# A change to a kernel

A Trainium2 kernel in raw Bass. Each change is traced through the code before it is run; then its result is given, and at the end why.

## The inputs

From the reference program:

~~~python
D_MODEL = 1024
BATCH = 1
SEQ = 512
DEPTH = 2
ROPE_THETA = 10000.0
QBLOCK = 128
NORM_EPS = 1e-6
NEG_INF = -1e30
MLA_HEADS = 8
MLA_Q_LORA = 384
MLA_KV_LORA = 256
MLA_NOPE = 64
MLA_ROPE = 32
MLA_V = 64
SWA_HEADS = 8
SWA_KV_HEADS = 2
SWA_HD = 64
SWA_WINDOW = 128
DIFF_HEADS = 4
DIFF_HD = 64
FOX_HEADS = 8
FOX_HD = 64
FORGET_BIAS_MEAN = 3.0
EVEN_WIDTH = MLA_HEADS * MLA_V + SWA_HEADS * SWA_HD
ODD_WIDTH = DIFF_HEADS * 2 * DIFF_HD + FOX_HEADS * FOX_HD
EVEN_SPLITS = [MLA_Q_LORA, MLA_KV_LORA, MLA_ROPE, SWA_HEADS * SWA_HD,
               SWA_KV_HEADS * SWA_HD, SWA_KV_HEADS * SWA_HD, EVEN_WIDTH]
ODD_SPLITS = [DIFF_HEADS * 2 * DIFF_HD, DIFF_HEADS * 2 * DIFF_HD, DIFF_HEADS * 2 * DIFF_HD,
              FOX_HEADS * FOX_HD, FOX_HEADS * FOX_HD, FOX_HEADS * FOX_HD, FOX_HEADS, ODD_WIDTH]
EVEN_IN = sum(EVEN_SPLITS)
ODD_IN = sum(ODD_SPLITS)
N_MIXERS = 2
CONV_WIDTH = 31
HGRN_HEADS = 8
HGRN_DK = D_MODEL // HGRN_HEADS
CHUNK = 64
D_FF = 4 * D_MODEL
def setup_inputs(seed=0):
    out = dict(first_inputs(seed))
    for name, value in second_inputs(seed + 1).items():
        if name != "x":
            out[name + "_2"] = value
    return out
def setup_inputs(seed=0):
    import zlib
    import numpy as np
    out = dict(_drawn_inputs(seed))
    spreads = {}
    factors = {'b_ada': 2.865,
     'g_pre': 4.902,
     'g_post': 6.233,
     'ev_q_norm': 8.0,
     'ev_kv_norm': 8.0,
     'ev_sinks': 8.0,
     'od_subln': 34.402,
     'norm1_g_2': 4.009,
     'ada_b_2': 2.728,
     'conv_dw_b_2': 21.962,
     'conv_ln_g_2': 5.139,
     'conv_ln_b_2': 43.147,
     'hgrn_lb_logits_2': 8.0,
     'hgrn_gn_g_2': 6.204,
     'norm2_g_2': 4.842}
    for name, (base, spread) in spreads.items():
        noise = np.random.default_rng([zlib.crc32(name.encode()), seed]).standard_normal(out[name].shape)
        drawn = base * np.exp(spread * noise) if base else spread * noise
        out[name] = __import__('jax').numpy.asarray(drawn.astype(out[name].dtype))
    for name, factor in factors.items():
        out[name] = (out[name] * factor).astype(out[name].dtype)
    return out
~~~

## The kernel

This version passes the check below. Parts that the changes do not touch are left out, as marked.

~~~python
import numpy as np
import concourse.bass as bass
from concourse import mybir
from contextlib import ExitStack
F32, F32R, BF16, U8 = mybir.dt.float32, mybir.dt.float32r, mybir.dt.bfloat16, mybir.dt.uint8
ALU, ACT, AX = mybir.AluOpType, mybir.ActivationFunctionType, mybir.AxisListType
P, S, D = 128, 512, 1024
C = D // P
NT = S // P
RING = 4
AHEAD = RING - 1
ADA_RING = 2
# ... lines 13 to 20 left out
    at, where = 0, {}
# ... lines 22 to 36 left out
        at, n = TABLES[name]
# ... lines 38 to 78 left out
        at, n = VECTORS[name]
# ... lines 80 to 99 left out
    ev, od, hg, ci = I["ev_w_in"][0], I["od_w_in"][0], I["hgrn_w_in_2"][0], I["conv_w_in_2"][0]
# ... lines 101 to 137 left out
class Signal:
    def __init__(self, sem):
        self.sem, self.total = sem, 0
    def take(self, n):
        m = Mark(self.sem, self.total)
        self.total += n
        return m
class Mark:
    def __init__(self, sem, base):
        self.sem, self.base = sem, base
    def at(self, k, less=0):
        return k + (self.base - less)
def build(nc, x_in, vec_in, tab_in, mask_in, w_in, ada_in, out, upto=99):
    ctx = ExitStack()
    with ctx:
        sems = {}
        free_places = {"evacuated_act": RING, "evacuated_dve": RING, "a_split": 2, "glu": 2}
        def signal(name):
            if name not in sems:
                sems[name] = Signal(ctx.enter_context(nc.semaphore(name)))
                sems[name].total = free_places.get(name, 0)
            return sems[name]
        def sb(name, shape, dt=F32):
            return ctx.enter_context(nc.sbuf_tensor(name, shape, dt))
        XT = sb("xT", [P, C, S])
        HH, HL = sb("h_hi", [P, C, S], F32R), sb("h_lo", [P, C, S], F32R)
        RAW = sb("w_raw", [P, RING, D])
        WH, WL = sb("w_hi", [P, RING, D], F32R), sb("w_lo", [P, RING, D], F32R)
        ADA = sb("ada_raw", [P, ADA_RING, D])
        VEC, TAB = sb("vectors", [P, NV]), sb("tables", [P, NTAB])
        MASKS = sb("level_masks", [P, 2, len(LEVELS), P], U8)
        MOD = sb("mod", [P, 24 + 24 + 48 + 48])
        COND = sb("cond", [P, 16])
        GAIN = sb("gains", [P, 64])
        BM = sb("masks_bf16", [P, 3, P], BF16)
        STAT = sb("stats", [P, 128])
# ... lines 174 to 177 left out
        def view(kb, shape, size=None):
            n = int(np.prod(shape))
            a = AR[:, int(kb * 256):int(kb * 256) + n]
            if len(shape) == 1:
                return a
            names = "abcd"[:len(shape)]
            return a.rearrange(f"p ({' '.join(names)}) -> p {' '.join(names)}", **{names[i]: shape[i] for i in range(len(shape))})
        bank = [ctx.enter_context(nc.psum_tensor(f"bank{i}", [P, S], F32)) for i in range(8)]
        proj_bank = bank[0:4]
        def vec(name, i=0, n=1):
            at, _ = VECTORS[name]
            return VEC[:, at + i:at + i + n]
# ... lines 190 to 199 left out
        w_lo_ready = ctx.enter_context(nc.semaphore("w_lo_ready"))
        tile_done = ctx.enter_context(nc.semaphore("tile_done"))
        ada_used = ctx.enter_context(nc.semaphore("ada_used"))
        out_sent = ctx.enter_context(nc.semaphore("out_sent"))
        class Own:
            def __init__(self, name):
                self.sem, self.n = ctx.enter_context(nc.semaphore(name)), 0
# ... lines 207 to 210 left out
        def split_hi(eng, slot, turn, n):
            eng.wait_ge(arrived[slot], 16 * turn + 16)
            eng.wait_ge(tile_done, n + 1)
            nc.scalar.activation(WH[:, slot, :], RAW[:, slot, :], ACT.Copy).then_inc(w_hi_ready, 1)
        def split_lo(eng, slot, n):
            eng.wait_ge(w_hi_ready, n + 1)
            nc.vector.tensor_tensor(WL[:, slot, :], RAW[:, slot, :], WH[:, slot, :].bitcast(F32), ALU.subtract).then_inc(w_lo_ready, 1)
# ... lines 218 to 229 left out
        class Project:
            def __init__(self, count, K, M, hi, lo, ready, evac, evac_engine="act", unrolled=False, rows=P, dve_work=None):
                self.n0, self.count, self.K, self.M, self.hi, self.lo = next_tile[0], count, K, M, hi, lo
                next_tile[0] += count
                self.dve_work = dve_work
                self.ready, self.evac, self.who, self.unrolled, self.rows = ready, evac, evac_engine, unrolled, rows
                self.free = signal("evacuated_" + evac_engine).take(count)
# ... lines 237 to 243 left out
            def pe(self, pe):
                for m, k in self.ready:
                    pe.wait_ge(m.sem, m.at(k))
                def body(n, t, slot, turn, j, half):
                    pe.wait_ge(w_lo_ready, n + 1 + RING)
                    pe.wait_ge(self.free.sem, self.free.at(t, less=RING - 1))
                    o = proj_bank[slot][0:self.M, :]
                    for k in range(self.K):
                        cols = slice(k * self.M, (k + 1) * self.M)
                        nc.tensor.matmul(o, WH[:, slot, cols], self.hi[:, k, :], start=(k == 0), stop=False)
                        nc.tensor.matmul(o, WH[:, slot, cols], self.lo[:, k, :], start=False, stop=False)
                        last = nc.tensor.matmul(o, WL[:, slot, cols], self.hi[:, k, :], start=False, stop=(k == self.K - 1))
                    last.then_inc(tile_done, 1)
                self.loop(pe, body)
            def act(self, act):
                def body(n, t, slot, turn, j, half):
                    ahead = (slot + AHEAD) % RING
                    if not isinstance(n, int) or n + AHEAD < N_TILES:
                        split_hi(act, ahead, turn + (1 if slot + AHEAD >= RING else 0), n + AHEAD)
                    if self.who == "act":
                        act.wait_ge(tile_done, n + 1 + RING)
                        self.evac(act, proj_bank[slot], t, j, half, self.free)
                self.loop(act, body)
            def dve(self, dve):
                def body(n, t, slot, turn, j, half):
                    if not isinstance(n, int) or n + AHEAD < N_TILES:
                        split_lo(dve, (slot + AHEAD) % RING, n + AHEAD)
                    if self.who == "dve":
                        dve.wait_ge(tile_done, n + 1 + RING)
                        self.evac(dve, proj_bank[slot], t, j, half, self.free)
# ... lines 274 to 279 stand in the diff
            return evac
        class Stage:
            def pe(self, e): pass
            def act(self, e): pass
            def dve(self, e): pass
        class FirstAda(Stage):
            def __init__(self):
                self.done, self.read = signal("ada_done").take(1), signal("mod_ready").take(1)
            def pe(self, pe):
                for t in range(ADA_FIRST):
                    if t % 4 == 0:
                        pe.wait_ge(first_ada[t // 4], 16)
                    for k in range(C):
                        last = nc.tensor.matmul(bank[5][:, t:t + 1], first_tiles[:, t, k * P:(k + 1) * P], COND[:, k:k + 1],
                                                start=(k == 0), stop=(k == C - 1))
                last.then_inc(self.done.sem, 1)
            def dve(self, dve):
                dve.wait_ge(self.done.sem, self.done.at(1))
                nc.vector.tensor_tensor(MOD[:, 0:ADA_FIRST], bank[5][:, 0:ADA_FIRST], vec("b_ada0", 0, ADA_FIRST), ALU.add).then_inc(self.read.sem, 1)
                dve.wait_ge(self.read.sem, self.read.at(1))
        first_tiles = view(0, (ADA_FIRST, D))
        def ada_tile(pe, a, column):
# ... lines 302 to 304 left out
            for k in range(C):
                last = nc.tensor.matmul(bank[3][:, column:column + 1], ADA[:, place % ADA_RING, k * P:(k + 1) * P], COND[:, cond + k:cond + k + 1],
                                        start=(k == 0), stop=(k == C - 1))
            last.then_inc(ada_used, 1)
        NS = 16
        def norm_scratch(kb):
            return view(kb, (2, S)), view(kb + 4, (2, S)), view(kb + 8, (2, S)), view(kb + 12, (S,)), view(kb + 14, (S,))
        class Norm(Stage):
            def __init__(self, src, n, gain, bias, hi, lo, at, scratch_kb=NS, ready=(), out=None, add=None, func=None, layer=False):
                self.src, self.n, self.gain, self.bias, self.hi, self.lo, self.at = src, n, gain, bias, hi, lo, at
                self.sq, self.t, self.h, self.rstd, self.mean = norm_scratch(scratch_kb)
                self.ready, self.out, self.addto, self.func, self.layer = ready, out, add, func, layer
                self.sq_ready, self.sq_used = signal("sq_ready").take(n), signal("sq_used").take(n + (n if layer else 0))
                self.std, self.t_ready = signal("std_ready").take(1), signal("normed").take(n)
                self.h_ready, self.split = signal("gained").take(0 if out else n), signal("h_split").take(0 if out else n)
                self.mean_ready = signal("mean_ready").take(1 if layer else 0)
                self.center = signal("centered").take(n if layer else 0)
            def pe(self, pe):
                for m, k in self.ready:
                    pe.wait_ge(m.sem, m.at(k))
                if self.layer:
                    for k in range(self.n):
                        last = nc.tensor.matmul(bank[6][:], ones, self.src[:, k, :], start=(k == 0), stop=(k == self.n - 1))
                        last.then_inc(self.sq_used.sem, 1)
# ... lines 329 to 395 left out
        def run(s):
            stages.append(s)
            return s
        class Do(Stage):
            def __init__(self, pe=None, act=None, dve=None):
                self._pe, self._act, self._dve = pe, act, dve
            def pe(self, e):
                if self._pe: self._pe(e)
            def act(self, e):
                if self._act: self._act(e)
            def dve(self, e):
                if self._dve: self._dve(e)
# ... lines 408 to 426 left out
        class Tokens(Stage):
            def __init__(self, items, ready=()):
                self.items, self.ready = items, ready
                self.done, self.copied = signal("v_transposed").take(len(items)), signal("v_copied").take(len(items))
            def pe(self, pe):
# ... lines 432 to 435 left out
                for i, (src, p0, w, dst) in enumerate(self.items):
# ... lines 437 to 439 left out
                    for t in range(NT):
                        last = nc.tensor.transpose(b[:, t * w:(t + 1) * w], src[:, t * P:(t + 1) * P], tab("ident", slice(p0, p0 + w), p0, w))
                    last.then_inc(self.done.sem, 1)
            def act(self, act):
                for i, (src, p0, w, dst) in enumerate(self.items):
                    act.wait_ge(self.done.sem, self.done.at(i + 1))
                    nc.scalar.activation(dst, bank[6 + i % 2][:, 0:NT * w].rearrange("p (t w) -> p t w", w=w), ACT.Copy).then_inc(self.copied.sem, 1)
        class Rope(Stage):
            def __init__(self, items, perm, cos, sin, t1, t2, ready=()):
                self.items, self.perm, self.cos, self.sin, self.t1, self.t2, self.ready = items, perm, cos, sin, t1, t2, ready
                self.rotated, self.roped = signal("rotated").take(len(items)), signal("roped").take(len(items))
# ... lines 451 to 458 left out
            def dve(self, dve):
                for m, k in self.ready:
                    dve.wait_ge(m.sem, m.at(k))
                for i, (z, rows) in enumerate(self.items):
                    dve_done(nc.vector.tensor_tensor(self.t1[rows, :], z, tab(self.cos, rows), ALU.mult))
                    dve.wait_ge(self.rotated.sem, self.rotated.at(i + 1))
                    dve_done(nc.vector.tensor_tensor(self.t2[rows, :], bank[4 + i % 2][rows, :], tab(self.sin, rows), ALU.mult))
                    dve.wait_ge(dve_done.sem, dve_done.n)
                    nc.vector.tensor_tensor(z, self.t1[rows, :], self.t2[rows, :], ALU.add).then_inc(self.roped.sem, 1)
                    dve.wait_ge(self.roped.sem, self.roped.at(i + 1))
        class Attention(Stage):
            def __init__(self, heads, scale, finish, e, pt, ready=(), window=False, sink=None, forget=None, lam=None, dv=64, ada=0):
                self.heads, self.scale, self.finish, self.E, self.PT = heads, scale, finish, e, pt
                self.ready, self.window, self.sink, self.forget, self.lam, self.dv = ready, window, sink, forget, lam, dv
                self.units = [(h, i) for h in range(len(heads)) for i in range(NT)]
                self.maps = len(heads[0][0])
                rows = len(self.units) * self.maps
                self.ada, self.rows, self.mod_ready = ada, rows, signal("mod_ready").take(1)
                self.per_out = 2 if dv == 64 else 1
                self.scored, self.max_ready = signal("scored").take(rows), signal("max_ready").take(rows)
                self.exp_ready, self.p_ready = signal("exp_ready").take(rows), signal("p_ready").take(len(self.units))
                self.turned, self.pt_ready = signal("turned").take(len(self.units)), signal("pt_ready").take(len(self.units))
                self.out_done = signal("out_done").take(len(self.units))
                self.out_read = signal("out_read").take(len(heads) // self.per_out)
            def keys(self, i):
                return range(i - 1 if self.window and i else 0, i + 1) if self.window else range(i + 1)
            def pe(self, pe):
# ... lines 486 to 489 left out
                for u in range(U + 2):
# ... lines 491 to 508 left out
                    if 1 <= u <= U:
# ... lines 510 to 515 left out
                        for a in range(n):
                            last = nc.tensor.transpose(bank[6][:, a * P:(a + 1) * P], self.E[:, (v * self.maps) % 4, a * P:(a + 1) * P], ident)
                        last.then_inc(self.turned.sem, 1)
                    if u >= 2:
# ... lines 520 to 527 left out
                        for a, j in enumerate(js):
                            last = nc.tensor.matmul(bank[7][p0:p0 + self.dv, i * P:(i + 1) * P], self.heads[h][1](j), self.PT[:, v % 2, a * P:(a + 1) * P],
                                                    start=(a == 0), stop=(a == len(js) - 1))
                        last.then_inc(self.out_done.sem, 1)
            def act(self, act):
                U = len(self.units)
                for u in range(U + 1):
                    if u < U:
                        h, i = self.units[u]
                        w = P * len(self.keys(i))
                        for m in range(self.maps):
# ... lines 539 to 542 left out
                            ins = nc.scalar.activation(self.E[:, r % 4, 0:w], bank[4 + r % 2][:, 0:w], ACT.Exp, bias=STAT[:, 8 + r % 4:9 + r % 4],
                                                       scale=self.scale, accum_out=STAT[:, 16 + r % 4:17 + r % 4])
# ... lines 545 to 558 left out
            def dve(self, dve):
# ... lines 560 to 567 left out
                for u in range(U + 3):
# ... lines 569 to 585 left out
                    if 1 <= u <= U:
# ... lines 587 to 589 left out
                        for m in range(self.maps):
# ... lines 591 to 598 left out
                            if m == 1:
                                dve_done(nc.vector.tensor_tensor(ri, ri, self.lam, ALU.mult))
                                dve.wait_ge(dve_done.sem, dve_done.n)
                                E1, E2 = self.E[:, (r - 1) % 4, 0:w], self.E[:, r % 4, 0:w]
# ... lines 603 to 628 left out
            def dve(d):
                nc.vector.tensor_tensor(GAIN[:, 8:16], MOD[:, 24 * l + 16:24 * l + 24], vec("g_post", 8 * l, 8), ALU.mult).then_inc(ready.sem, 1)
                d.wait_ge(ready.sem, ready.at(1))
            run(Do(None, None, dve))
        def mod_gain(l):
            at = 24 * l
            ready = signal("gains").take(1)
            def dve(d):
                nc.vector.scalar_tensor_tensor(GAIN[:, 0:8], MOD[:, at + 8:at + 16], 1.0, vec("g_pre", 8 * l, 8), ALU.add, ALU.mult).then_inc(ready.sem, 1)
                d.wait_ge(ready.sem, ready.at(1))
            def act(a):
                a.wait_ge(ready.sem, ready.at(1))
            run(Do(None, act, dve))
        def even_layer():
            run(FirstAda())
            mod_gain(0)
            n1 = run(Norm(XT, C, lambda k: GAIN[:, k:k + 1], lambda k: MOD[:, k:k + 1], HH, HL, 0))
            G, Q, KV, Z = view(0, (8, S)), view(16, (8, S)), view(32, (8, S)), view(48, (12, S))
            VM, VS = view(72, (NT, 8, 64)), view(80, (NT, P))
# ... lines 648 to 655 left out
            items = [(KV[64:128, h, :], 64, 64, VM[:, :, h, :]) for h in range(8)] + [(Z[:, 11, :], 0, P, VS)]
            tv = run(Tokens(items, ready=[(pk.free, 8)]))
# ... lines 658 to 675 left out
                                gated_finish(4, G, tmp, None), E, PT, ready=[(mla.out_read, 4)], window=True, sink=True, ada=48))
            gate_gain(0)
            Y = view(32, (8, S))
            yp = run(Project(8, C, P, HH, HL, [(swa.out_read, 4)], plain_evac(Y, 0)))
            np0 = run(Norm(Y, C, lambda k: GAIN[:, 8 + k:9 + k], None, None, None, 0, ready=[(yp.free, 8)],
                           out=lambda k: XT[:, k, :], add=lambda k: XT[:, k, :]))
# ... lines 682 to 691 stand in the diff
                for i in range(len(self.items)):
                    pe.wait_ge(self.squared.sem, self.squared.at(i + 1))
                    if i >= 2:
                        pe.wait_ge(self.rooted.sem, self.rooted.at(i - 1))
                    nc.tensor.matmul(bank[4 + i % 2][:], ones, self.sq[:, i % 2, :], start=True, stop=True).then_inc(self.summed.sem, 1)
            def act(self, act):
                for m, k in self.ready:
                    act.wait_ge(m.sem, m.at(k))
                for i, (src, gain, gate) in enumerate(self.items):
                    if i >= 2:
                        act.wait_ge(self.summed.sem, self.summed.at(i - 1))
                    nc.scalar.activation(self.sq[:, i % 2, :], src, ACT.Square).then_inc(self.squared.sem, 1)
                    act.wait_ge(self.summed.sem, self.summed.at(i + 1))
                    if i >= 2:
                        act.wait_ge(self.split.sem, self.split.at(i - 1))
                    nc.scalar.activation(self.r[:, i % 2, :], bank[4 + i % 2][:], ACT.Sqrt, bias=vec("eps"), scale=1.0 / P).then_inc(self.rooted.sem, 1)
            def dve(self, dve):
                for m, k in self.ready:
                    dve.wait_ge(m.sem, m.at(k))
                for i, (src, gain, gate) in enumerate(self.items):
                    dve.wait_ge(self.rooted.sem, self.rooted.at(i + 1))
                    r = self.r[:, i % 2, :]
                    dve_done(nc.vector.reciprocal(r, r))
# ... lines 715 to 726 stand in the diff
            mod_gain(1)
            n1 = run(Norm(XT, C, lambda k: GAIN[:, k:k + 1], lambda k: MOD[:, 24 + k:25 + k], HH, HL, 0, ready=[xready]))
            G, Z = view(0, (8, S)), view(16, (25, S))
            a1 = run(Project(25, C, P, HH, HL, [(n1.split, C)], plain_evac(Z, 0)))
            a2 = run(Project(8, C, P, HH, HL, [], plain_evac(G, 0, ACT.Silu)))
            DVT, FVT = view(66, (NT, 4 * P)), view(74, (NT, 4 * P))
            tv = run(Tokens([(Z[:, 17 + i, :], 0, P, (DVT if i < 4 else FVT)[:, :, (i % 4) * P:(i % 4 + 1) * P]) for i in range(8)], ready=[(a2.free, 8)]))
# ... lines 734 to 756 left out
            def forget_act(a):
# ... lines 758 to 760 left out
                nc.scalar.activation(NF, NF, ACT.Ln, bias=ones[0:8, 0:1], scale=1.0).then_inc(fa.sem, 1)
                a.wait_ge(fg.sem, fg.at(6))
                nc.scalar.activation(STAT[:, 42:44], STAT[:, 40:42], ACT.Exp).then_inc(fa.sem, 1)
# ... lines 764 to 775 left out
            hn = run(HeadNorm([(Z[:, h, :], vec("subln"), G[:, h, :]) for h in range(4)], HH, HL, 0, 50, 1.0 - lam_init, ready=[(fox.out_read, 4)]))
# ... lines 777 to 784 left out
            def dve(d):
                nc.vector.scalar_tensor_tensor(GAIN[:, 16:24], MOD[:, at + 8:at + 16], 1.0, vec("norm1", 8 * l, 8), ALU.add, ALU.mult).then_inc(ready.sem, 1)
                nc.vector.scalar_tensor_tensor(GAIN[:, 24:32], MOD[:, at + 32:at + 40], 1.0, vec("norm2", 8 * l, 8), ALU.add, ALU.mult).then_inc(ready.sem, 1)
                d.wait_ge(ready.sem, ready.at(2))
            run(Do(None, lambda a: a.wait_ge(ready.sem, ready.at(2)), dve))
        def residual(gate_at):
            def evac(eng, b, t, j, half, free):
                x = XT[:, bass.ds(t, 1), :].rearrange("p a s -> p (a s)")
                g = MOD[:, bass.ds(t + gate_at, 1)]
                nc.vector.scalar_tensor_tensor(x, b[:], g, x, ALU.mult, ALU.add).then_inc(free.sem, 1)
            return evac
        def mlp(l, xr):
# ... lines 797 to 800 left out
            for g in range(4):
                squared, a_hi, a_split = signal("a_squared").take(8), signal("a_hi").take(8), signal("a_split").take(8)
                relued = signal("relued").take(8)
                def evac(eng, b, t, j, half, free, squared=squared, a_split=a_split, relued=relued):
                    eng.wait_ge(a_split.sem, a_split.at(t, less=1))
                    nc.scalar.activation(R2[:, j % 2, :], b[:], ACT.Relu).then_inc(free.sem, 1)
                    eng.wait_ge(free.sem, free.at(t, less=-1))
                    nc.scalar.activation(A2[:, j % 2, :], R2[:, j % 2, :], ACT.Square).then_inc(squared.sem, 1)
                def work(eng, t, j, half, squared=squared, a_hi=a_hi, a_split=a_split):
                    eng.wait_ge(squared.sem, squared.at(t, less=-1))
                    nc.vector.tensor_copy(AH[:, bass.ds(t, 1), :].rearrange("p a s -> p (a s)"), A2[:, j % 2, :]).then_inc(a_hi.sem, 1)
                    eng.wait_ge(a_hi.sem, a_hi.at(t, less=-1))
                    nc.vector.tensor_tensor(AL[:, bass.ds(t, 1), :].rearrange("p a s -> p (a s)"), A2[:, j % 2, :],
                                            AH[:, bass.ds(t, 1), :].rearrange("p a s -> p (a s)").bitcast(F32), ALU.subtract).then_inc(a_split.sem, 1)
# ... lines 815 to 819 left out
        AH = nc.alloc_sbuf_tensor_at("a_hi_t", [P, 8, S], F32R, offset=arena_offset + 48 * 1024)
        AL = nc.alloc_sbuf_tensor_at("a_lo_t", [P, 8, S], F32R, offset=arena_offset + 64 * 1024)
        def conv_layer(xready):
            mod_gain2(0)
            n1 = run(Norm(XT, C, lambda k: GAIN[:, 16 + k:17 + k], lambda k: MOD[:, 48 + k:49 + k], HH, HL, 0, ready=[xready]))
# ... lines 825 to 827 left out
            def pad(d):
                nc.vector.memset(U[:, :, 0:PAD], 0.0).then_inc(padded.sem, 1)
                nc.vector.memset(U[:, :, PAD + S:W], 0.0).then_inc(padded.sem, 1)
# ... lines 831 to 833 left out
            def conv_evac(eng, b, t, j, half, free):
                if j % 2 == 0:
                    c = bass.ds(half, 1)
                    nc.scalar.activation(U[:, c, PAD:PAD + S].rearrange("p a s -> p (a s)"), b[:], ACT.Copy).then_inc(free.sem, 1)
                else:
                    eng.wait_ge(glu.sem, glu.at(half, less=1))
                    nc.scalar.activation(SG[:, j // 2, :], b[:], ACT.Sigmoid).then_inc(free.sem, 1)
            def conv_work(eng, t, j, half):
# ... lines 842 to 844 left out
                eng.wait_ge(pc.free.sem, pc.free.at(t, less=-1))
                u = U[:, bass.ds(c, 1), :].rearrange("p a s -> p (a s)")
                y = Y[:, bass.ds(c, 1), :].rearrange("p a s -> p (a s)")
                nc.vector.tensor_tensor(u[:, PAD:PAD + S], u[:, PAD:PAD + S], SG[:, j // 2, :], ALU.mult).then_inc(glu.sem, 1)
                eng.wait_ge(glu.sem, glu.at(c, less=-1))
                at, _ = VECTORS["dw_w"]
                bat, _ = VECTORS["dw_b"]
                nc.vector.tensor_scalar(y, u[:, 0:S], VEC[:, bass.ds(c * TAPS + at, 1)], VEC[:, bass.ds(c + bat, 1)], ALU.mult, ALU.add).then_inc(taps.sem, 1)
                for tap in range(1, TAPS):
                    eng.wait_ge(taps.sem, taps.at(c * TAPS, less=-tap))
                    nc.vector.scalar_tensor_tensor(y, u[:, tap:tap + S], VEC[:, bass.ds(c * TAPS + (at + tap), 1)], y, ALU.mult, ALU.add).then_inc(taps.sem, 1)
                eng.wait_ge(taps.sem, taps.at(c * TAPS, less=-TAPS))
            pc = Project(16, C, P, HH, HL, [(n1.split, C)], conv_evac, dve_work=conv_work)
            run(pc)
            ln = run(Norm(Y, C, lambda k: vec("ln_g", k), lambda k: vec("ln_b", k), HH, HL, 0, scratch_kb=0, ready=[(taps, 8 * TAPS)], func=ACT.Silu, layer=True))
# ... lines 860 to 867 stand in the diff
                self.kmul = signal("k_scaled").take(2)
                self.dx, self.ex = signal("decay_ready").take(16), signal("decay_exp").take(18)
                self.x_ready, self.scored, self.picked = signal("level_ready").take(18), signal("level_scored").take(20), signal("level_picked").take(16)
                self.ax, self.pv = signal("cross_ready").take(4), signal("pv_done").take(2)
                self.summed = signal("o_copied").take(1)
                self.o_ready = signal("o_ready").take(1)
            @staticmethod
            def order(d, r):
                return r if d == 0 else NT - 1 - r
            def pe(self, pe):
                for m, k in self.after:
                    pe.wait_ge(m.sem, m.at(k))
                for d in range(2):
                    tl = lambda r: slice(self.order(d, r) * P, self.order(d, r) * P + P)
                    for ev in range(10):
                        pe.wait_ge(self.x_ready.sem, self.x_ready.at(9 * d + min(ev, 8) + 1))
                        b = bank[4 + ev % 2]
                        if ev >= 2:
                            pe.wait_ge(self.picked.sem, self.picked.at(8 * d + ev - 1))
                        elif d:
                            pe.wait_ge(self.ax.sem, self.ax.at(2))
                        if ev < 8:
                            for j in range(NT):
                                c = slice(j * P, (j + 1) * P)
                                lhs = self.K[:, d, c] if ev == 0 else self.X[:, (ev - 1) % 2, c]
                                rhs = self.Q[:, c] if ev == 0 else self.X[:, (ev - 1) % 2, c]
                                last = nc.tensor.matmul(b[:, c], lhs, rhs, start=True, stop=True)
                        elif ev == 8:
                            last = nc.tensor.matmul(b[:, 0:3 * P], self.KE[:, tl(0)], self.QS[:, 0:3 * P], start=True, stop=True)
                        else:
# ... lines 898 to 903 stand in the diff
                        o = bank[7 - d][:, tl(r)]
                        pairs = [(self.order(d, r), self.A[:, tl(r)])]
                        for q in range(r):
                            at = (0, 3, 5)[q] + r - q - 1
                            pairs.append((self.order(d, q), self.AX[:, at * P:(at + 1) * P]))
                        for i, (src, a) in enumerate(pairs):
                            last = nc.tensor.matmul(o, self.VT[:, src, :], a, start=(i == 0), stop=(i == len(pairs) - 1))
                    last.then_inc(self.pv.sem, 1)
            def act(self, act):
                for d in range(2):
                    act.wait_ge(self.mixed.sem, self.mixed.at(d + 1))
                    nc.scalar.activation(self.B[:, d, :], self.B[:, d, :], ACT.Ln).then_inc(self.logged.sem, 1)
# ... lines 916 to 921 stand in the diff
                        nc.scalar.activation(v[:, :, m:2 * m], v[:, :, m:2 * m], ACT.Exp, scale=-sign).then_inc(self.ex.sem, 1)
                    if d:
                        act.wait_ge(self.scored.sem, self.scored.at(10))
                    B3 = self.B[:, d, :].rearrange("p (b c) -> p b c", c=P)
                    edge = P - 1 if d == 0 else 0
                    nc.scalar.activation(self.ET, B3[:, :, edge], ACT.Exp)
                    nc.scalar.activation(self.E2, self.B[:, d, :], ACT.Exp).then_inc(self.ex.sem, 1)
                    act.wait_ge(self.dx.sem, self.dx.at(8 * d + 8))
                    nc.scalar.activation(self.KE, self.KE, ACT.Exp, scale=-1.0).then_inc(self.ex.sem, 1)
                    if d:
# ... lines 932 to 937 stand in the diff
            def dve(self, dve):
                lb, om = GAIN[:, 32 + self.h:33 + self.h], GAIN[:, 40 + self.h:41 + self.h]
                for m, k in self.after:
                    dve.wait_ge(m.sem, m.at(k))
                for d in range(2):
                    b = self.B[:, d, :]
                    dve_done(nc.vector.tensor_scalar(b, b, om, lb, ALU.mult, ALU.add))
                    nc.vector.tensor_scalar(self.K[:, d, :], self.K[:, d, :], om, None, ALU.mult).then_inc(self.kmul.sem, 1)
                    dve.wait_ge(dve_done.sem, dve_done.n)
                    nc.vector.tensor_scalar(b, b, 2.0 ** -63, None, ALU.max).then_inc(self.mixed.sem, 1)
                for d in range(2):
                    B = self.B[:, d, :]
                    dve.wait_ge(self.logged.sem, self.logged.at(d + 1))
                    dve.wait_ge(self.kmul.sem, self.kmul.at(d + 1))
                    for j in range(NT):
                        tile = B[:, j * P:(j + 1) * P]
                        tile = tile if d == 0 else tile[:, ::-1]
                        last = dve_done(nc.vector.tensor_tensor_scan(tile, ones, tile, 0.0, ALU.mult, ALU.add))
                    dve.wait_ge(dve_done.sem, dve_done.n)
                    def sub(l):
                        if l >= 2 or d:
                            dve.wait_ge(self.x_ready.sem, self.x_ready.at(9 * d + (l if l >= 2 else 0)))
                        if l < len(LEVELS):
                            m = LEVELS[l]
                            v = self.DX[:, l % 2, :].rearrange("p (b c) -> p b c", c=2 * m)
                            src = B.rearrange("p (b c) -> p b c", c=2 * m)
                            at = m - 1 if d == 0 else m
                        else:
                            m = P // 2
                            v = self.KE.rearrange("p (b c) -> p b c", c=P)
                            src = B.rearrange("p (b c) -> p b c", c=P)
# ... lines 969 to 971 left out
                        nc.vector.tensor_tensor(v, src, src[:, :, at:at + 1].to_broadcast([P, S // (2 * m), 2 * m]), ALU.subtract).then_inc(self.dx.sem, 1)
                    def pick(ev):
                        dve.wait_ge(self.scored.sem, self.scored.at(10 * d + ev + 1))
                        A3 = self.A.rearrange("p (b c) -> p b c", c=P)
                        b3 = bank[4 + ev % 2][:].rearrange("p (b c) -> p b c", c=P)
                        if ev == 0:
                            if d:
                                dve.wait_ge(self.pv.sem, self.pv.at(1))
                            nc.vector.tensor_tensor(A3, b3, ident.unsqueeze(1).to_broadcast([P, NT, P]), ALU.mult).then_inc(self.picked.sem, 1)
                        else:
                            dve.wait_ge(self.picked.sem, self.picked.at(8 * d + ev))
                            nc.vector.copy_predicated(A3, MASKS[:, d, ev - 1, :].unsqueeze(1).to_broadcast([P, NT, P]), b3).then_inc(self.picked.sem, 1)
                    sub(0)
# ... lines 985 to 990 stand in the diff
                        x = self.X[:, l % 2, :].rearrange("p (b c) -> p b c", c=2 * m)
                        left, right = (self.K[:, d, :], self.Q) if d == 0 else (self.Q, self.K[:, d, :])
                        left, right = (y.rearrange("p (b c) -> p b c", c=2 * m) for y in (left, right))
                        nc.vector.tensor_tensor(x[:, :, 0:m], e[:, :, 0:m], left[:, :, 0:m], ALU.mult)
# ... lines 995 to 1000 stand in the diff
                    o = slice(1, 4) if d == 0 else slice(2, None, -1)
                    dve_done(nc.vector.tensor_tensor(self.KE, self.KE, self.K[:, d, :], ALU.mult))
                    dve_done(nc.vector.tensor_tensor(QS3[:, 0:3, :], q3[:, o, :], e3[:, o, :], ALU.mult))
                    dve.wait_ge(dve_done.sem, dve_done.n)
                    dve_done(nc.vector.tensor_copy(QS3[:, 3:5, :], QS3[:, 1:3, :]))
                    dve_done(nc.vector.tensor_copy(QS3[:, 5, :], QS3[:, 2, :]))
                    dve.wait_ge(dve_done.sem, dve_done.n)
                    e1, e2 = (self.ET[:, self.order(d, r):self.order(d, r) + 1] for r in (1, 2))
                    dve_done(nc.vector.tensor_scalar(QS3[:, 1:3, :], QS3[:, 1:3, :], e1, None, ALU.mult))
                    dve_done(nc.vector.tensor_scalar(QS3[:, 4, :], QS3[:, 4, :], e2, None, ALU.mult))
                    dve.wait_ge(dve_done.sem, dve_done.n)
                    nc.vector.tensor_scalar(QS3[:, 2, :], QS3[:, 2, :], e2, None, ALU.mult).then_inc(self.x_ready.sem, 1)
                dve.wait_ge(self.summed.sem, self.summed.at(1))
                dve.wait_ge(self.pv.sem, self.pv.at(2))
                nc.vector.tensor_tensor(self.OS, self.OS, bank[6][:], ALU.add).then_inc(self.o_ready.sem, 1)
        def lower_bounds():
            s1, s2 = signal("lb_steps"), signal("lb_exp").take(1)
            s1 = s1.take(9)
            a, b, c = STAT[:, 64:72], STAT[:, 72:80], STAT[:, 80:88]
            l0, l1 = vec("lb", 0, 8), vec("lb", 8, 8)
            def dve(d):
# ... lines 1022 to 1035 left out
                step(nc.vector.tensor_tensor(GAIN[:, 32:40], c, a, ALU.subtract))
                step(nc.vector.tensor_scalar(GAIN[:, 40:48], GAIN[:, 32:40], -1.0, 1.0, ALU.mult, ALU.add))
            def act(e):
                e.wait_ge(s1.sem, s1.at(3))
                nc.scalar.activation(STAT[:, 64:80], STAT[:, 64:80], ACT.Exp).then_inc(s2.sem, 1)
            run(Do(None, act, dve))
        def hgrn(xr):
# ... lines 1043 to 1055 stand in the diff
                    elif t <= 2:
# ... lines 1057 to 1072 stand in the diff
        if upto >= 3:
            final = xready = conv_layer(xready)
        if upto >= 4:
            final = xready = mlp(0, xready)
        if upto >= 5:
            final = xready = hgrn(xready)
        if upto >= 6:
# ... lines 1080 to 1087 left out
        def _(sp):
            def weights(first, end):
                def load(n, slot):
                    sp.wait_ge(w_lo_ready, n + 1)
                    sp.dma_start(RAW[:, slot, :], w_in[bass.ds(n, 1), :, :].rearrange("a p m -> p (a m)")).then_inc(arrived[slot], 16)
# ... lines 1093 to 1108 left out
            sp.dma_start(view(64, (2 * len(LEVELS) * P,)), mask_in).then_inc(inputs_in, 16)
# ... lines 1110 to 1136 left out
def kernel(**inputs):
    import concourse.bacc as _bacc
    from concourse.bass_utils import run_bass_kernel_spmd as _run
    I = {k: np.ascontiguousarray(v) for k, v in inputs.items()}
# ... lines 1141 to 1155 left out
~~~

## The check

Each version is built for the chip and then run in the instruction-level simulator with its race detector on. The run must end, and the outputs must be finite and agree with the reference within bounds. A version can fail by a data race, a semaphore race, a deadlock, NaN or inf, wrong values, a read of memory that it has not written, or a refusal by the build. The simulator fills memory that was never written with NaN and refuses most reads of bytes that still belong to an earlier tile.

## Change 1, to the kernel above

~~~diff
--- before.py
+++ after.py
@@ -274,6 +274,28 @@
                     if self.dve_work:
                         self.dve_work(dve, t, j, half)
                 self.loop(dve, body)
+        class Interleaved(Project):
+            def pe_part(self, pe, t, part):
+                n = self.n0 + t
+                slot = n % RING
+                if part == 0:
+                    pe.wait_ge(w_lo_ready, n + 1 + RING)
+                    pe.wait_ge(self.free.sem, self.free.at(t, less=RING - 1))
+                for k in range(part * self.K // 2, (part + 1) * self.K // 2):
+                    cols, o = slice(k * P, (k + 1) * P), proj_bank[slot][:]
+                    nc.tensor.matmul(o, WH[:, slot, cols], self.hi[:, k, :], start=(k == 0), stop=False)
+                    nc.tensor.matmul(o, WH[:, slot, cols], self.lo[:, k, :], start=False, stop=False)
+                    last = nc.tensor.matmul(o, WL[:, slot, cols], self.hi[:, k, :], start=False, stop=(k == self.K - 1))
+                if part == 1:
+                    last.then_inc(tile_done, 1)
+            def act_part(self, act, t):
+                n = self.n0 + t
+                act.wait_ge(tile_done, n + 1 + RING)
+                self.evac(act, proj_bank[n % RING], t, t % RING, t // 2, self.free)
+                split_hi(act, (n + AHEAD) % RING, (n + AHEAD) // RING, n + AHEAD)
+            def dve_part(self, dve, t):
+                n = self.n0 + t
+                split_lo(dve, (n + AHEAD) % RING, n + AHEAD)
         def plain_evac(dst, at, func=ACT.Copy, rows=slice(0, P)):
             def evac(eng, b, t, j, half, free):
                 nc.scalar.activation(dst[rows, bass.ds(t + at, 1), :].rearrange("p a s -> p (a s)"), b[rows, :], func).then_inc(free.sem, 1)
@@ -682,10 +704,12 @@
             return (np0.t_ready, C)
         xready = even_layer()
         class HeadNorm(Stage):
-            def __init__(self, items, hi, lo, at, scratch_kb, scale=1.0, ready=()):
+            def __init__(self, items, hi, lo, at, scratch_kb, scale=1.0, ready=(), plain=None):
+                self.plain = plain
                 self.items, self.hi, self.lo, self.at, self.scale, self.ready = items, hi, lo, at, scale, ready
                 n = len(items)
-                self.sq, self.r, self.t = view(scratch_kb, (2, S)), view(scratch_kb + 4, (2, S)), view(scratch_kb + 8, (S,))
+                self.t = view(scratch_kb, (S,))
+                self.sq, self.r = view(scratch_kb + 2, (min(n, 2), S)), view(scratch_kb + 2 + 2 * min(n, 2), (min(n, 2), S))
                 self.squared, self.summed = signal("head_squared").take(n), signal("head_summed").take(n)
                 self.rooted, self.split = signal("head_rooted").take(n), signal("head_split").take(n)
             def pe(self, pe):
@@ -715,12 +739,28 @@
                     dve.wait_ge(dve_done.sem, dve_done.n)
                     dve_done(nc.vector.scalar_tensor_tensor(self.t, src, gain, r, ALU.mult, ALU.mult))
                     dve.wait_ge(dve_done.sem, dve_done.n)
+                    if self.plain is not None:
+                        nc.vector.tensor_tensor(self.plain, self.t, gate, ALU.mult).then_inc(self.split.sem, 1)
+                        continue
                     dve_done(nc.vector.scalar_tensor_tensor(self.t, self.t, self.scale, gate, ALU.mult, ALU.mult))
                     dve.wait_ge(dve_done.sem, dve_done.n)
                     dve_done(nc.vector.tensor_copy(self.hi[:, self.at + i, :], self.t))
                     dve.wait_ge(dve_done.sem, dve_done.n)
                     nc.vector.tensor_tensor(self.lo[:, self.at + i, :], self.t, self.hi[:, self.at + i, :].bitcast(F32), ALU.subtract).then_inc(self.split.sem, 1)
                 dve.wait_ge(self.split.sem, self.split.at(len(self.items)))
+        class Split(Stage):
+            def __init__(self, src, n, hi, lo, ready):
+                self.src, self.n, self.hi, self.lo, self.ready = src, n, hi, lo, ready
+                self.high, self.split = signal("o_hi").take(n), signal("o_split").take(n)
+            def act(self, act):
+                for m, k in self.ready:
+                    act.wait_ge(m.sem, m.at(k))
+                for k in range(self.n):
+                    nc.scalar.activation(self.hi[:, k, :], self.src[:, k, :], ACT.Copy).then_inc(self.high.sem, 1)
+            def dve(self, dve):
+                for k in range(self.n):
+                    dve.wait_ge(self.high.sem, self.high.at(k + 1))
+                    nc.vector.tensor_tensor(self.lo[:, k, :], self.src[:, k, :], self.hi[:, k, :].bitcast(F32), ALU.subtract).then_inc(self.split.sem, 1)
         final, final_src = xready, XT[:]
         lam_init = 0.8 - 0.6 * float(np.exp(-0.3))
         def odd_layer(xready):
@@ -860,8 +900,8 @@
             pr = run(Project(8, C, P, HH, HL, [(ln.split, C)], residual(48 + 16), evac_engine="dve"))
             return (pr.free, 8)
         class HgrnHead(Stage):
-            def __init__(self, h, buf, after):
-                self.h, self.after = h, after
+            def __init__(self, h, buf, after, weave=None):
+                self.h, self.after, self.weave = h, after, weave
                 self.Q, self.K, self.B, self.VT, self.A, self.AX = buf["Q"], buf["K"], buf["B"], buf["VT"], buf["A"], buf["AX"]
                 self.DX, self.X, self.QS, self.KE, self.E2, self.OS, self.ET = (buf[k] for k in ("DX", "X", "QS", "KE", "E2", "OS", "ET"))
                 self.mixed, self.logged = signal("gate_mixed").take(2), signal("gate_logged").take(2)
@@ -898,6 +938,9 @@
                             nc.tensor.matmul(b[:, 0:2 * P], self.KE[:, tl(1)], self.QS[:, 3 * P:5 * P], start=True, stop=True)
                             last = nc.tensor.matmul(b[:, 2 * P:3 * P], self.KE[:, tl(2)], self.QS[:, 5 * P:6 * P], start=True, stop=True)
                         last.then_inc(self.scored.sem, 1)
+                        g = 10 * d + ev
+                        if self.weave and g % 2:
+                            self.weave.pe_part(pe, g // 4, g % 4 // 2)
                     pe.wait_ge(self.picked.sem, self.picked.at(8 * d + 8))
                     pe.wait_ge(self.ax.sem, self.ax.at(2 * d + 2))
                     for r in range(NT):
@@ -916,6 +959,9 @@
                 for d in range(2):
                     sign = -1.0 if d == 0 else 1.0
                     for l, m in enumerate(LEVELS):
+                        g = 10 * d + l + 1
+                        if self.weave and (g + 3) % 4 == 0 and g >= 5:
+                            self.weave.act_part(act, (g - 5) // 4)
                         act.wait_ge(self.dx.sem, self.dx.at(8 * d + l + 1))
                         v = self.DX[:, l % 2, :].rearrange("p (b c) -> p b c", c=2 * m)
                         nc.scalar.activation(v[:, :, 0:m], v[:, :, 0:m], ACT.Exp, scale=sign)
@@ -932,6 +978,10 @@
                         act.wait_ge(self.pv.sem, self.pv.at(1))
                     for i in range(2):
                         act.wait_ge(self.scored.sem, self.scored.at(10 * d + 9 + i))
+                        if self.weave and (d, i) == (0, 1):
+                            self.weave.act_part(act, 1)
+                        if self.weave and (d, i) == (1, 1):
+                            self.weave.act_part(act, 4)
                         nc.scalar.activation(self.AX[:, 3 * P * i:3 * P * (i + 1)], bank[4 + i][:, 0:3 * P], ACT.Copy).then_inc(self.ax.sem, 1)
                 act.wait_ge(self.pv.sem, self.pv.at(1))
                 nc.scalar.activation(self.OS, bank[7][:], ACT.Copy).then_inc(self.summed.sem, 1)
@@ -985,6 +1035,9 @@
                     dve_done(nc.vector.tensor_copy(STAT[:, 60:61], vec("zero")))
                     nc.vector.tensor_copy(STAT[:, 61:62], vec("zero")).then_inc(self.x_ready.sem, 1)
                     for l, m in enumerate(LEVELS):
+                        g = 10 * d + l + 1
+                        if self.weave and (g + 3) % 4 == 0 and g >= 5:
+                            self.weave.dve_part(dve, (g - 5) // 4)
                         sub(l + 1)
                         dve.wait_ge(self.ex.sem, self.ex.at(9 * d + l + 1))
                         e = self.DX[:, l % 2, :].rearrange("p (b c) -> p b c", c=2 * m)
@@ -995,6 +1048,8 @@
                         nc.vector.tensor_tensor(x[:, :, m:2 * m], e[:, :, m:2 * m], right[:, :, m:2 * m], ALU.mult).then_inc(self.x_ready.sem, 1)
                         pick(l)
                     pick(len(LEVELS))
+                    if self.weave and d:
+                        self.weave.dve_part(dve, 4)
                     dve.wait_ge(self.ex.sem, self.ex.at(9 * d + 9))
                     QS3 = self.QS.rearrange("p (b c) -> p b c", c=P)
                     q3, e3 = (y.rearrange("p (b c) -> p b c", c=P) for y in (self.Q, self.E2))
@@ -1043,13 +1098,13 @@
             mod_gain2(1)
             lower_bounds()
             n1 = run(Norm(XT, C, lambda k: GAIN[:, 16 + k:17 + k], lambda k: MOD[:, 96 + k:97 + k], HH, HL, 0, ready=[xr]))
-            buf = dict(Q=view(0, (S,)), K=view(2, (2, S)), B=view(6, (2, S)), A=view(14, (S,)), DX=view(16, (2, S)), X=view(20, (2, S)),
-                       QS=view(24, (6 * P,)), KE=view(27, (S,)), E2=view(29, (S,)), AX=view(31, (6 * P,)), VT=view(34, (NT, P)),
-                       OS=view(36, (S,)), ET=STAT[:, 90:94])
-            VF, GF = view(10, (S,)), view(12, (S,))
-            last = (n1.split, C)
-            for h in range(8):
-                both = signal("gates_read").take(0)
+            shared = dict(A=view(28, (S,)), DX=view(30, (2, S)), X=view(34, (2, S)), QS=view(38, (6 * P,)), KE=view(41, (S,)),
+                          E2=view(43, (S,)), AX=view(45, (6 * P,)), VT=view(48, (NT, P)), OS=view(50, (S,)), ET=STAT[:, 90:94])
+            OH = view(60, (8, S))
+            def head_buffers(h):
+                at = 14 * (h % 2)
+                return dict(shared, Q=view(at, (S,)), K=view(at + 2, (2, S)), B=view(at + 6, (2, S)), VF=view(at + 10, (S,)), GF=view(at + 12, (S,)))
+            def head_evac(buf):
                 def evac(eng, b, t, j, half, free):
                     if t == 0:
                         nc.scalar.activation(buf["Q"], b[:], ACT.Silu).then_inc(free.sem, 1)
@@ -1057,16 +1112,22 @@
                         nc.scalar.activation(buf["B"][:, t - 1, :], b[:], ACT.Sigmoid)
                         nc.scalar.activation(buf["K"][:, t - 1, :], b[:], ACT.Sigmoid, scale=-1.0).then_inc(free.sem, 1)
                     elif t == 3:
-                        nc.scalar.activation(VF, b[:], ACT.Copy).then_inc(free.sem, 1)
+                        nc.scalar.activation(buf["VF"], b[:], ACT.Copy).then_inc(free.sem, 1)
                     else:
-                        nc.scalar.activation(GF, b[:], ACT.Silu).then_inc(free.sem, 1)
-                run(Do(None, (lambda e, last=last: e.wait_ge(last[0].sem, last[0].at(last[1])))))
-                pj = run(Project(5, C, P, HH, HL, [last], evac, unrolled=True))
-                tv = run(Tokens([(VF, 0, P, buf["VT"])], ready=[(pj.free, 5)]))
-                hh = run(HgrnHead(h, buf, [(tv.copied, 1)]))
-                hn = run(HeadNorm([(buf["OS"], vec("gn", h), GF)], AH, AL, h, 38, ready=[(hh.o_ready, 1)]))
+                        nc.scalar.activation(buf["GF"], b[:], ACT.Silu).then_inc(free.sem, 1)
+                return evac
+            pj = run(Project(5, C, P, HH, HL, [(n1.split, C)], head_evac(head_buffers(0)), unrolled=True))
+            for h in range(8):
+                buf = head_buffers(h)
+                tv = run(Tokens([(buf["VF"], 0, P, buf["VT"])], ready=[(pj.free, 5)]))
+                nxt = Interleaved(5, C, P, HH, HL, [], head_evac(head_buffers(h + 1))) if h < 7 else None
+                hh = run(HgrnHead(h, buf, [(tv.copied, 1)], weave=nxt))
+                pj = nxt
+                hn = run(HeadNorm([(buf["OS"], vec("gn", h), buf["GF"])], None, None, h, 52, ready=[(hh.o_ready, 1)], plain=OH[:, h, :]))
                 last = (hn.split, 1)
-            pr = run(Project(8, C, P, AH, AL, [last], residual(96 + 16), evac_engine="dve"))
+            so = run(Split(OH, C, HH, HL, ready=[last]))
+            last = (so.split, C)
+            pr = run(Project(8, C, P, HH, HL, [last], residual(96 + 16), evac_engine="dve"))
             return (pr.free, 8)
         if upto >= 2:
             final = xready = odd_layer(xready)
~~~

### Trace

1. The diff, hunk by hunk.
 - `Interleaved(Project)`: one projection tile is issued in two PE halves, plus `act_part` and `dve_part`. It touches banks 0-3, WH/WL/RAW, `w_hi_ready`, `w_lo_ready`, `tile_done` and `free`.
 - `HeadNorm`: adds `plain`, puts scratch `t` first, and sizes `sq`/`r` by `min(n, 2)`.
 - `Split`: a new stage, ACT copy to hi and DVE subtract to lo, with `o_hi` and `o_split`.
 - `HgrnHead`: `weave` argument. The PE hook is at odd g, the ACT hooks are in the level loop and cross loop, and the DVE hooks are in the level loop and after the last pick.
 - `hgrn`: two 14 KiB head buffers, shared buffers at 28-52 KiB, head-norm scratch at 52, `OH` at 60, and the last projection reads HH/HL.

2. How many levels are there? `for ev in range(10)` has ev 0 as diagonal, `ev < 8` as levels and 8, 9 as cross events. `signal("level_picked").take(16)` gives 8 picks per direction, so `len(LEVELS)` is 7 and l runs 0..6.

3. PE hook: `if self.weave and g % 2: self.weave.pe_part(pe, g // 4, g % 4 // 2)`. g=1 gives (0,0), 3 (0,1), 5 (1,0), 7 (1,1), 9 (2,0), 11 (2,1), 13 (3,0), 15 (3,1), 17 (4,0), 19 (4,1). K=8 gives k 0..3 then 4..7, with start at k=0 and stop at k=7. All five tiles are complete.

4. ACT hook: in the level loop g = 10d+l+1, so d=0 gives 1..7 and d=1 gives 11..17. The condition `(g + 3) % 4 == 0 and g >= 5` holds at g=5 (t=0), 13 (t=2) and 17 (t=3). The cross loop adds `(0, 1)` for t=1 and `(1, 1)` for t=4. All five tiles are evacuated, each with a `split_hi` of tile n+3. The evacuations run in order 0,1,2,3,4.

5. DVE hook: the same condition gives t=0 at g=5, t=2 at g=13 and t=3 at g=17. After `pick(len(LEVELS))` stands `if self.weave and d: self.weave.dve_part(dve, 4)`. With d=0 this is false. Is t=1 called elsewhere on the DVE? g=9 is never reached, since d=0 ends at g=7, and no other `dve_part` call is printed in the diff. The few lines left out inside `sub` belong to the unchanged kernel, which has no such method. So `split_lo` for tile n0+4 is never issued: each woven head makes 5 hi splits but only 4 lo splits.

6. Consequence for data in head 0's weave. Let n0 be its first tile. Lo splits counted without the RING offset stand at n0+3 on entry (tiles up to n0+2, from the ahead splits of the earlier projection). `dve_part(0)` makes n0+4, t=2 makes n0+5, t=3 makes n0+6, t=4 makes n0+7; n0+8 was due. PE tile t=4 waits `w_lo_ready, n + 1 + RING`, a net n0+5, met by the increment for tile n0+5. It then multiplies WL of slot (n0+4)%4, which still holds the low part of tile n0. That value is finite and small, a wrong correction. Does this race? `split_lo` of n0+5 waited for `w_hi_ready` n0+6, so WH of n0+4 is complete, and WL of that slot is next written only after `split_hi(n0+8)`, which waits for tile n0+4. No race there.

7. Does the RAW reload race? The load of n0+8 waits for a net n0+5, again given after tile n0+5's lo split. That split follows ACT's hi splits of n0+4 and n0+5, and RAW of n0+4 has no other reader. Closed by the in-order `w_hi_ready` chain.

8. Does the shortage stop the queues? Head 1's weave, with first tile n, enters with net n+2 in place of n+3. PE t=0 needs n+1 and t=1 needs n+2: met. DVE at g=5 gives n+3, which meets t=2 at g=9. DVE at g=13 gives n+4. It needs only earlier picks (through ev 1 of d=1, scored at g=11) and ACT's t=2 part, whose `tile_done` comes at g=11. PE t=3 at g=13 passes. DVE t=3 at g=17 gives n+5 and PE t=4 passes. Head 1 completes.

9. Head 2's weave enters with net n+1. PE t=0 needs n+1: passes. PE t=1 at g=5 needs n+2. DVE reaches l=4 after pick(3), and ACT's `split_hi(n+3)` needs load n+3, which needs net n: present. Net becomes n+2 and PE t=1 passes. At g=9 PE runs `pe_part(2, 0)`, which needs net n+3. The only remaining DVE increments are at g=13 and later. To get there DVE in d=1 must execute `pick(0)`, which waits `self.scored.at(10 * d + ev + 1)` = 11. The eleventh `scored` comes from PE at g=10, behind the blocked wait. ACT cannot help: beyond the RING offset, `w_lo_ready` is raised only by `split_lo`. PE and DVE wait on each other for ever.

10. Could SP release it? The weights queue only waits on `w_lo_ready` and raises `arrived`. No.

11. Buffers. HeadNorm with n=1 uses `t` 52-54, `sq` 54-56 and `r` 56-58 KiB; `OH` spans 60-76. The existing `FVT` reaches 82 KiB, so this fits. `sq[:, i % 2]` only sees i=0.

12. Does the woven evacuation overwrite a buffer in use? Head h's weave writes buffers of parity h+1, last read by head h-1, `GF` being last in its HeadNorm. ACT's first part stands behind `dx` of head h, which DVE raises only after HeadNorm's `dve.wait_ge(self.split.sem, ...)`. Closed.

13. Does `Split` overwrite HH under projection reads? ACT's tile 4 evacuation waits for its `tile_done`. The Trainium skill's TensorE page says matmuls complete in program order, so all earlier HH reads are over. Tokens in bank 6 follow the earlier o_ready chain through HeadNorm's `squared` on PE. Closed.

14. Weighing. The stale WL in head 0 is a numerical fault visible only at the output comparison. The blocked PE wait in head 2's weave is met on every schedule and prevents the run from ending. No race or never-written read was found before it. The forecast is a hang, with PE at `w_lo_ready` and DVE at `level_scored`.

Verdict before the run: it deadlocks (chance of passing: 2 in 100).

### Result

The version deadlocked.

~~~text
DeadlockException: Deadlock detected!
simulate(): machine quiescent with 14 timeline(s) still parked — deadlock:
  Core 0: DVE waits for ACT, ACT waits for PE, PE waits for DVE.
  The program has branches, so an instruction said to be still to come may never run.
  Core 0: DVE is stuck at I-16828 (TensorTensor, kernel.py:217): w_hi_ready (Sem111) is 185 and must be >= 186. ACT I-11405 (Activation, kernel.py:214) would add 1, but comes 5 instructions after I-11399, where ACT is stuck; 67 more instructions
~~~

## Trying a fix

The message puts DVE in `split_lo`, with `w_hi_ready` at 185 and 186 needed; its last line is cut off. Step 5's missing tile 1 is real, but this cycle comes sooner. In direction 1, `dve_part(dve, 4)` waits for tile n0+7's hi split, a net n0+8, while tile 3's `act_part` gave n0+7. Likely n0 is 178, head 0's weave. ACT issues that split at (1, 1), after `scored` 20; PE needs `x_ready` 18 for `scored` 19; DVE raises it below the hook, with `QS3[:, 2, :]`. The change's hook line set this off. A repair can issue tile 4's lo split after that increment and supply tile 1's in direction 0, where the same position would deadlock too. One call behind the increment serves both and keeps ACT's order.

~~~diff
--- before.py
+++ after.py
@@ -1049,6 +1049,4 @@
                         pick(l)
                     pick(len(LEVELS))
-                    if self.weave and d:
-                        self.weave.dve_part(dve, 4)
                     dve.wait_ge(self.ex.sem, self.ex.at(9 * d + 9))
                     QS3 = self.QS.rearrange("p (b c) -> p b c", c=P)
@@ -1066,4 +1064,6 @@
                     dve.wait_ge(dve_done.sem, dve_done.n)
                     nc.vector.tensor_scalar(QS3[:, 2, :], QS3[:, 2, :], e2, None, ALU.mult).then_inc(self.x_ready.sem, 1)
+                    if self.weave:
+                        self.weave.dve_part(dve, 4 if d else 1)
                 dve.wait_ge(self.summed.sem, self.summed.at(1))
                 dve.wait_ge(self.pv.sem, self.pv.at(2))
~~~

`x_ready` 9 and 18 now precede the DVE hook, so PE can raise `scored` 10 and 20 and ACT can make the hi splits. Each woven head makes five lo splits, in order 0 to 4, and tile 1's arrives before PE's tile 4 at g=17. Entry counts stay at n+3. The new DVE wait in direction 0 rests only on PE's finished tile 1. The remaining risk is a buffer race hidden so far; the printed waits cover the reuse. Chance of passing: 88 in 100.

The patched version passed the check.

The run confirms that the moved call ends the deadlock and that the version passes; it was not run on a chip. The patch cures the order and keeps the weave, with the low split now behind the `QS3` work. Its `else 1` was not tested alone. "Likely n0 is 178" rests on left-out lines. "rests only on PE's finished tile 1" is false: `split_hi` also needs `scored` 10, `arrived` and tile n0's `tile_done`.

## Why change 1 failed

The rule, from the code: a wait must not precede, on its own queue, the increment that its producer needs. Before the change no `split_lo` stood inside `HgrnHead.dve`, so no wait for `w_hi_ready` there held back `x_ready`; the projection ran as a stage of its own. The missing low split for t=1 is a separate fault. A chip would hang as well, since these are semaphore waits of the program itself; not run.

The trace in hindsight. The forecast was right, but by a wrong cause.

- Step 3, "All five tiles are complete", and step 4, "All five tiles are evacuated": the hooks are counted rightly, but in head 0 tile 4's second half and its evacuation are never reached.
- Step 5 saw `dve_part(dve, 4)` after the last pick and looked only at the missing t=1. It did not set the position against `x_ready` 18.
- Step 6, "t=4 makes n0+7": in head 0 that split never issues. The count stays at n0+6.
- Step 8, "Head 1 completes": head 0's weave already blocks, so head 1 is not reached.
- Step 14, "met on every schedule" in head 2, and "DVE at `level_scored`": head 2 is not reached, and DVE stops at `w_hi_ready`. Its "PE at `w_lo_ready`" is false too: by the code PE passes the woven wait at g=17 and stops at `x_ready` 18.

The missing t=1 split is real in the code, and the patched version supplies it. Its own effects were not run. Step 9's cycle stays untested.

To carry over. When work is woven into another stage's queues, place each woven wait against the host stage's later increments on the same queue, and follow whether the awaited increment depends on one of them, through other engines too. Do this for every part from the first use on, the last part included, besides counting the parts per engine.
